# A change to a kernel

A Trainium2 kernel in raw Bass. Each change is traced through the code before it is run; then its result is given, and at the end why.

## The inputs

From the reference program:

~~~python
D_MODEL = 1024
BATCH = 1
SEQ = 512
DEPTH = 1
N_META = 16
GLA_H = 4
GLA_DK = D_MODEL // 2 // GLA_H
GLA_DV = D_MODEL // GLA_H
GLA_LR = 16
GLA_TAU = 16.0
GLA_CHUNK = 64
DSA_H = 16
DSA_DH = D_MODEL // DSA_H
DSA_Q_LORA = D_MODEL // 4
DSA_KV_LAT = D_MODEL // 8
IDX_H = 8
IDX_D = 64
TOPK_MAX = 256
QBLK = 128
ML_H = 4
ML_DK = D_MODEL // 2 // ML_H
ML_DV = D_MODEL // ML_H
ML_CONV = 4
ML_CHUNK = 64
T5_BUCKETS = 32
T5_MAX_DIST = 128
D_FF = 4 * D_MODEL
EPS = 1e-6
NEG = -1e30
COL_SPLITS = (
    GLA_H * GLA_DK, GLA_H * GLA_DK, GLA_H * GLA_DV, GLA_H * GLA_DV, GLA_LR,
    DSA_Q_LORA, DSA_KV_LAT, IDX_D, IDX_H,
    ML_H * ML_DK, ML_H * ML_DK, ML_H * ML_DV, ML_H * ML_DV, ML_H, ML_H,
    D_MODEL, D_MODEL, D_MODEL,
)
N_COLS = sum(COL_SPLITS)
kernel_name = "hybrid_gla_dsa_mlstm_trunk"
~~~

The reference program's inputs, by name, type and shape:

~~~text
x: float32 [1, 512, 1024]
meta_tokens: float32 [16, 1024]
t5_bias: float32 [32, 16]
g_pre_mix: float32 [1, 1024]
w_in: float32 [1, 1024, 9696]
b_in: float32 [1, 9696]
w_gla_a2: float32 [1, 16, 512]
b_gla_a: float32 [1, 512]
g_gla_head: float32 [1, 256]
w_br_gla: float32 [1, 1024, 1024]
g_dsa_q: float32 [1, 256]
w_dsa_uq: float32 [1, 256, 2048]
w_idx_q: float32 [1, 256, 512]
g_dsa_kv: float32 [1, 128]
w_dsa_uv: float32 [1, 16, 128, 64]
idx_ln_g: float32 [1, 64]
idx_ln_b: float32 [1, 64]
w_br_dsa: float32 [1, 1024, 1024]
ml_conv: float32 [1, 4, 1024]
ml_f_bias: float32 [1, 4]
g_ml_head: float32 [1, 256]
w_br_ml: float32 [1, 1024, 1024]
w_out: float32 [1, 1024, 1024]
g_post_mix: float32 [1, 1024]
g_pre_mlp: float32 [1, 1024]
w_up: float32 [1, 1024, 4096]
w_down: float32 [1, 4096, 1024]
g_post_mlp: float32 [1, 1024]
~~~

## The kernel

This version passes the check below. Parts that the changes do not touch are left out, as marked.

~~~python
import concourse.bass as bass
from concourse import mybir
from contextlib import ExitStack
FP32 = mybir.dt.float32
F32R = mybir.dt.float32r
BF16 = mybir.dt.bfloat16
U32 = mybir.dt.uint32
ACT = mybir.ActivationFunctionType
ALU = mybir.AluOpType
D = 1024
SEQ = 512
META = 16
ALL = META + SEQ
HALF = ALL // 2
P = 128
KT = D // P
QT = SEQ // P
# ... lines 18 to 20 left out
DSA_H = 16
IDX_H = 8
# ... lines 23 to 27 left out
LPITCH = 656
# ... lines 29 to 31 left out
TILE_AT = [0, 112, 240, 368, 496]
TILE_ROWS = [112, 128, 128, 128, META]
TILE_KEYS = [128, 256, 384, 512, ALL]
BIAS_AT = [368, 256, 128, 0]
LEVELS = [64, 32, 16, 8, 4, 2, 1]
# ... lines 37 to 60 left out
COLUMNS = {"gq": C_GQ, "gk": C_GK, "gr": C_GR, "cq": C_CQ, "ckv": C_CKV, "ik": C_IK, "mq": C_MQ, "mk": C_MK,
           "mo": C_MO, "gate": C_GATE}
WIDTHS = {"ik": 64, "ig": 64, "ib": 64}
def row_sources(a, name, count, src):
    if name == "small":
        return [((0, 32 * n), a[src][0:1, c0:c0 + 32]) for n, c0 in enumerate(SMALL)]
    if name == "fb":
        return [((0, 64), a[src][0:1, 0:HEADS])]
    w = WIDTHS.get(name, P)
    if src == "ml_conv":
        return [((8 * k, 0), a[src][0, k:k + 1, :].rearrange("k (t p) -> (k t) p", p=P)) for k in range(4)]
    c0 = COLUMNS.get(name, 0)
    part = a[src][0, c0:c0 + count * w].rearrange("(t p) -> t p", p=w)
    if w == 64:
        return [((0, 0), part), ((0, 64), part)]
    return [((0, 0), part)]
# ... lines 77 to 83 stand in the diff
        self.kind, self.m, self.kt, self.both, self.rhs, self.off, self.width = kind, m, kt, both, rhs, off, width
def plan():
    chunks, tiles = [], {}
    state = {"done": 0, "slot": 0, "freed": [0, 0]}
    def tile(name, use, new=0, kind="F", **k):
        t = Tile(kind, **k)
        t.chunks = list(use)
# ... lines 91 to 101 left out
    def chunk(src, c0, ncol, kt=KT, k0=0, twice=False):
        chunks.append(dict(src=src, c0=c0, n=ncol, kt=kt, k0=k0, twice=twice, end=None))
        return len(chunks) - 1
    def feature(name, src, c0, m=P, kt=KT, both=False, twice=False, rhs="x"):
# ... lines 106 to 120 left out
    chunks.append(dict(src="w_in", c0=None, n=P, kt=KT, k0=0, twice=False, end=None))
    tile("small", [len(chunks) - 1], 1, both=True)
# ... lines 123 to 126 left out
    for m in range(4):
        tile(f"iq{m}", [c], int(m == 3), kind="F", m=P, kt=2, both=False, rhs="cq", off=m * P, width=512)
    latents = {}
    def query(h):
        if h // 4 not in latents:
            latents[h // 4] = chunk("w_dsa_uq", h // 4 * 512, 512, 2)
        tile(f"uq{h}", [latents[h // 4]], int(h % 4 == 3), kind="F", m=P, kt=2, both=False, rhs="cq", off=h % 4 * P, width=512)
    def gate(name):
        m = int(name[2:])
        feature(name, "w_in", (C_MO if name[:2] == "mo" else C_GATE + D) + m * P)
# ... lines 137 to 142 stand in the diff
        gate(name)
    for m in range(8):
        feature(f"yb{m}", "w_br_dsa", m * P, rhs="y")
    def gla(h):
        feature(f"gq{h}", "w_in", C_GQ + h * DK)
        feature(f"gk{h}", "w_in", C_GK + h * DK, both=True)
        tile(f"gg{h}", [], 0, kind="G")
    def pairs(name, c0, h):
        for v in range(2):
            feature(f"{name}{2 * h + v}", "w_in", c0 + (2 * h + v) * P)
    def gates(name, c0, m0, m1):
# ... lines 154 to 214 left out
def build(nc, a, line, scratch, rows, out):
    chunks, real, tl = plan()
    ctx = ExitStack()
    with ctx:
        def sb(name, shape, dt=FP32):
            return ctx.enter_context(nc.sbuf_tensor(name, shape, dt))
        def sem(name):
            return ctx.enter_context(nc.semaphore(name))
        def region(offset, specs):
            with ExitStack() as r:
                if offset:
                    r.enter_context(nc.sbuf_tensor(f"below_{specs[0][0]}", [P, offset // 4], FP32))
                return [r.enter_context(nc.sbuf_tensor(n, sh, dt)) for n, sh, dt in specs]
# ... lines 228 to 230 left out
        ident = sb("ident", [P, P])
# ... lines 232 to 240 left out
        small = sb("small", [P, ALL])
# ... lines 242 to 245 left out
        YO = MIXO + KT * SEQ * 4
        LO = YO + DSA_H * SEQ * 4
        PTO = LO + 4 * ALL * 4
        KVO = PTO + (2 * QT + 1) * 2 * P * 4
        xh, xl, mix = region(XO, [("xh", [P, KT, ALL], F32R), ("xl", [P, KT, ALL], F32R), ("mix", [P, KT, SEQ], FP32)])
        rline, oh, t5 = region(MIXO, [("rline", [DSA_H, LPITCH], FP32), ("oh", [BUCKETS, LINE], FP32),
                                      ("t5", [BUCKETS, DSA_H], FP32)])
        (table, L, PT, PTm, kvT, kvn, kvm, keep, low, psm, prec, q4, qlat, S, top8, rl, wi, stage) = region(YO, [
            ("table", [P, DSA_H, SEQ], FP32), ("L", [P, 4, ALL], FP32), ("PT", [P, 2, QT, 2 * P], FP32),
            ("PTm", [META, 2 * P], FP32), ("kvT", [P, ALL], FP32), ("kvn", [P, QT, P], FP32),
            ("kvm", [META, P], FP32), ("keep", [P, QT, ALL], BF16), ("low", [P, 72], FP32), ("psm", [P, 72], FP32),
            ("prec", [P, 72], FP32), ("q4", [P, 2, P], FP32), ("qlat", [P, DSA_H, SEQ], FP32), ("S", [P, QT, ALL], FP32),
            ("top8", [P, 8], FP32), ("rl", [P, 2, ALL], FP32), ("wi", [P, QT, IDX_H], FP32), ("stage", [P, SEQ], FP32)])
        hold = nc.dram_tensor("hold", (KT, P, SEQ), FP32).ap()
# ... lines 260 to 267 stand in the diff
        rk, ckv, ki, sqk = region(SO, [("rk", [P, ALL], FP32), ("ckv", [P, ALL], FP32), ("ki", [P, ALL], FP32),
                                       ("sqk", [P, ALL], FP32)])
        rq, xc = region(SO + QT * ALL * 4 + 64, [("rq", [P, SEQ], FP32), ("xc", [P, ALL], FP32)])
        X, Xm, gbc, junk, brow, ss = region(QO, [
            ("X", [P, QT, D], FP32), ("Xm", [META, D], FP32), ("gbc", [P, D], FP32), ("junk", [P, D], FP32),
            ("brow", [NROW, P], FP32), ("ss", [P, QT + 1], FP32)])
        mixh, mixl = region(XO, [("mixh", [P, KT, SEQ], F32R), ("mixl", [P, KT, SEQ], F32R)])
        yh, yl = region(YO, [("yh", [P, KT, SEQ], F32R), ("yl", [P, KT, SEQ], F32R)])
        AO = YO + 2 * KT * SEQ * 4
        (sgate, gtmp, vb, qh, kh, vh, vm, AT, ATm, sqo, rso, on, km) = region(AO, [
# ... lines 278 to 312 left out
        PA = [ctx.enter_context(nc.psum_tensor(f"PA{i}", [P, 1024], FP32)) for i in range(2)]
# ... lines 314 to 317 left out
        def two(t, n=P):
# ... lines 319 to 324 left out
        raw_in = [sem(f"raw_in{i}") for i in range(NRAW)]
        hi_done, split_done, gemm_done = sem("hi_done"), sem("split_done"), sem("gemm_done")
        gfree = [sem(f"gfree{i}") for i in range(2)]
        act_c, dve_c, pool_c = sem("act_chain"), sem("dve_chain"), sem("pool_chain")
        row_zero, ld_rows, ld_line = sem("row_zero"), sem("ld_rows"), sem("ld_line")
        ld_x, ld_pre = [sem(f"ld_x{t}") for t in range(QT + 1)], sem("ld_pre")
        masks, f16_ok = sem("masks"), sem("first16_ok")
        col_ps, col_ok, ss_zero, rs_ok, xn_ok = sem("col_ps"), sem("col_ok"), sem("ss_zero"), sem("rs_ok"), sem("xn_ok")
        xt_ps, xh_ok, xl_ok = sem("xt_ps"), sem("xh_ok"), sem("xl_ok")
        line_ps, line_ok, table_in = sem("line_ps"), sem("line_ok"), sem("table_in")
        line_out, line_rep = sem("line_out"), sem("line_rep")
        cqsq, kvsq, xcsq, ssq_ps = sem("cqsq"), sem("kvsq"), sem("xcsq"), sem("ssq_ps")
        rq_ok, rk_ok, xc_ok = sem("rq_ok"), sem("rk_ok"), sem("xc_ok")
        cqs_ok, kvT_ok, kn_ok, kvn_ps, kvn_ok = sem("cqs_ok"), sem("kvT_ok"), sem("kn_ok"), sem("kvn_ps"), sem("kvn_ok")
        hold_out, ld_mo, mo_sig = sem("hold_out"), sem("ld_mo"), sem("mo_sig")
        q4_ok, tail_in, gb_sig = sem("q4_ok"), sem("tail_in"), sem("gb_sig")
# ... lines 341 to 347 stand in the diff
        km_ok, sum_sq, av_ps, av_sq, av_ss, av_rs, on_ok = sem("km_ok"), sem("sum_sq"), sem("av_ps"), sem("av_sq"), sem("av_ss"), sem("av_rs"), sem("on_ok")
        sg_ok, silu_ok, y_ok, gate_ok, mix_ok = sem("sg_ok"), sem("silu_ok"), sem("y_ok"), sem("gate_ok"), sem("mix_ok")
        ld_v, zpad, cv_ok, cs_ok, qk_ok = sem("ld_v"), sem("zpad"), sem("cv_ok"), sem("cs_ok"), sem("qk_ok")
        fa_ok, fl_ok, u_ok, M_ok, uT_ps, uT_ok = sem("fa_ok"), sem("fl_ok"), sem("u_ok"), sem("M_ok"), sem("uT_ps"), sem("uT_ok")
        rows_out, mb_ok, md_ok, em_in, em_ok = sem("rows_out"), sem("mb_ok"), sem("md_ok"), sem("em_in"), sem("em_ok")
        s_ps, w_ok, at_ok, dn_ok, dn_sq = sem("s_ps"), sem("w_ok"), sem("at_ok"), sem("dn_ok"), sem("dn_sq")
        ms_ok, ms_d, M_one = sem("ms_ok"), sem("ms_d"), sem("M_one")
        ld_h, ld_g, tok_done, o_ss, h_ok, n_ok = sem("ld_h"), sem("ld_g"), sem("tok_done"), sem("o_ss"), sem("h_ok"), sem("n_ok")
        nt_ps, nh_ok, nl_ok = sem("nt_ps"), sem("nh_ok"), sem("nl_ok")
        U_ok, uh_ok, ul_ok, fin, out_done = sem("U_ok"), sem("uh_ok"), sem("ul_ok"), sem("fin"), sem("out_done")
# ... lines 358 to 364 stand in the diff
            return max(g + 1 - 2 * NHEADS2, 0)
        def pt_a_after(g):
            return g + 1 + (g == TAIL)
        def pairs_of(t, g):
            return t.rearrange("p (s n) -> p s n", s=2)[:, :, 0:TILE_ROWS[g // NHEADS2]]
        @block.sync
        def _(sp):
            for t in range(QT):
                sp.dma_start(X[:, t, :], a["x"][0, t * P:(t + 1) * P, :]).then_inc(ld_x[t], 16)
                if t == 0:
                    sp.dma_start(gbc[:, :], a["g_pre_mix"].broadcast_to([P, D])).then_inc(ld_pre, 16)
            sp.dma_start(Xm[:, :], a["meta_tokens"]).then_inc(ld_x[QT], 16)
            for c in real:
                if c["r"] == NRAW:
                    sp.wait_ge(row_zero, 1)
# ... lines 380 to 387 left out
                if c["r"] >= NRAW:
                    sp.wait_ge(split_done, c["r"] - NRAW + 1)
                if c["r"] == 4:
                    sp.wait_ge(line_ok, 1)
                    sp.dma_start(line, rline[:, 0:LINE]).then_inc(line_out, 16)
                if c["r"] == 6:
                    sp.wait_ge(line_out, 16)
                    sp.dma_start(scratch[:, :, 0:LINE], line.unsqueeze(0).broadcast_to([P, DSA_H, LINE])).then_inc(line_rep, 16)
                if c["r"] == 14:
# ... lines 397 to 402 stand in the diff
                                     a["w_in"][0, :, c0:c0 + 32].rearrange("(k p) n -> p k n", p=P)).then_inc(raw_in[c["raw"]], 16)
                    continue
                src = a[c["src"]][0, c["k0"] * P:(c["k0"] + c["kt"]) * P, c["c0"]:c["c0"] + c["n"]]
                src = src.rearrange("(k p) n -> p k n", p=P)
                w = c["n"] * (2 if c["twice"] else 1)
                dst = wraw[:, c["raw"], 0:c["kt"] * w].rearrange("p (k n) -> p k n", n=w)
                for rep in range(w // c["n"]):
                    sp.dma_start(dst[:, :, rep * c["n"]:(rep + 1) * c["n"]], src).then_inc(raw_in[c["raw"]], 16)
                if c["src"] == "w_down" and c["c0"] == 0 and c["k0"] == 0:
                    sp.wait_ge(h_ok, 2 * QT)
                    sp.dma_start(gains[:, 0, :], a["g_post_mlp"].broadcast_to([P, D])).then_inc(ld_g, 16)
            for t in range(QT):
                for hf in range(2):
                    sp.wait_ge(fin, 2 * t + hf + 1)
                    sp.dma_start(out[0, t * P:(t + 1) * P, hf * SEQ:(hf + 1) * SEQ],
                                 hres[:, t, hf * SEQ:(hf + 1) * SEQ]).then_inc(out_done, 16)
            sp.wait_ge(out_done, 16 * 2 * QT)
        @block.gpsimd
        def _(pool):
            nc.gpsimd.memset(ident[:, :], 0.0).then_inc(pool_c, 1)
# ... lines 423 to 432 left out
            nc.gpsimd.tensor_copy(identb[:, :], ident[:, :]).then_inc(masks, 1)
            nc.gpsimd.tensor_scalar(later_big[:, :], later_neg[:, :], -1.0, 1.0, ALU.mult, ALU.mult).then_inc(masks, 1)
# ... lines 435 to 441 left out
            for l, B in enumerate(LEVELS):
                v = lm[:, l, :].rearrange("p (n b) -> p n b", b=B)
                nc.gpsimd.affine_select(out=v, in_=v, compare_op=ALU.is_ge, fill=0.0, base=B - 1,
                                        pattern=[[2 * B, 64 // B], [0, B]], channel_multiplier=-1).then_inc(masks, 1)
            nc.gpsimd.tensor_copy(sel[:, :].rearrange("p (h q) -> p h q", q=META),
                                  ident[0:META, 0:META].unsqueeze(1).broadcast_to([META, IDX_H, META])).then_inc(masks, 1)
            pool.wait_ge(masks, 3 + len(LEVELS))
# ... lines 449 to 457 stand in the diff
                nc.gpsimd.tensor_scalar(hi, src, 1.0, 1.0, ALU.mult, ALU.mult).then_inc(hi_done, 1)
                pool.wait_ge(hi_done, c["r"] + 1)
                for at in range(0, n, PIECE):
                    to = min(at + PIECE, n)
                    part = nc.gpsimd.tensor_tensor(lo[:, at:to], src[:, at:to], hi[:, at:to].bitcast(FP32), ALU.subtract)
                part.then_inc(split_done, 1)
        @block.scalar
        def _(act):
# ... lines 466 to 472 left out
            def inv_root(t, src, width, wait=False, add=True):
# ... lines 474 to 479 left out
            def whole(name):
                act.wait_ge(gfree[tl[name].slot], tl[name].freed)
# ... lines 482 to 491 left out
            def input_high(t):
                if t == QT:
                    act.wait_ge(xt_ps, KT + 1)
                    nc.scalar.activation(xh[:, :, 0:META], GP[1][:, 0:KT * META].rearrange("p (k m) -> p k m", m=META),
                                         ACT.Copy).then_inc(xh_ok, 1)
                    act.wait_ge(xh_ok, KT + 1)
                    nc.scalar.activation(xm[:, :, 0:META], xh[:, :, 0:META].bitcast(FP32), ACT.Copy).then_inc(xh_ok, 1)
                    return
                for hf in range(2):
                    act.wait_ge(xt_ps, 2 * t + hf + 1)
                    nc.scalar.activation(xh[:, 4 * hf:4 * hf + 4, META + t * P:META + (t + 1) * P],
                                         bank(2 * (t % 2) + hf).rearrange("p (f n) -> p f n", n=P), ACT.Copy).then_inc(xh_ok, 1)
            input_norm(0)
            for t in range(1, QT):
                input_norm(t)
                input_high(t - 1)
                if t == 3:
                    act.wait_ge(line_ps, 1)
                    nc.scalar.activation(rline[:, 0:LINE], GP[0][0:DSA_H, 0:LINE], ACT.Copy, scale=-1.0).then_inc(line_ok, 1)
# ... lines 511 to 515 left out
            def gate_b(m):
                nc.scalar.activation(mix[:, m, :], ready(f"gb{m}")[:, 0:SEQ], ACT.Identity, bias=cc("gate", 8 + m)).then_inc(gfree[tl[f"gb{m}"].slot], 1)
            for k in range(2):
                nc.scalar.activation(cq[:, k, :], ready(f"cq{k}")[:, 0:SEQ], ACT.Identity, bias=cc("cq", k)).then_inc(gfree[tl[f"cq{k}"].slot], 1)
# ... lines 520 to 522 left out
            nc.scalar.activation(two(ki), halves(ready("ik")), ACT.Identity, bias=cc("ik")).then_inc(gfree[tl["ik"].slot], 1)
            act.wait_ge(ssq_ps, 1)
            inv_root(rq[:, :], PA[0][:, 0:SEQ], 2 * P).then_inc(rq_ok, 1)
            nc.scalar.activation(two(small), halves(ready("small")), ACT.Identity, bias=cc("small")).then_inc(gfree[tl["small"].slot], 1)
            act.wait_ge(xc_ok, 1)
            nc.scalar.activation(sqk[:, :], xc[:, :], ACT.Square).then_inc(xcsq, 1)
            nc.scalar.activation(two(ckv), halves(ready("ckv")), ACT.Identity, bias=cc("ckv")).then_inc(gfree[tl["ckv"].slot], 1)
            act.wait_ge(ssq_ps, 3)
            inv_root(two(rk), halves(PA[1]), P).then_inc(rk_ok, 1)
            whole("ckv")
# ... lines 533 to 535 left out
            inv_root(two(rk), halves(PA[1]), P).then_inc(rk_ok, 1)
            act.wait_ge(line_out, 16)
            gate_b(0)
            gate_b(1)
            act.wait_ge(kvn_ps, 1)
            nc.scalar.activation(kvn[:, :, :], PA[0][:, 0:QT * P].rearrange("p (t c) -> p t c", t=QT), ACT.Copy).then_inc(kvn_ok, 1)
# ... lines 542 to 549 stand in the diff
                nc.scalar.activation(stage[:, :], ready(f"mo{m}")[:, 0:SEQ], ACT.Identity, bias=cc("mo", m)).then_inc(gfree[tl[f"mo{m}"].slot], 1)
            def hold_away(m):
                whole(f"mo{m}")
                act.dma_start(hold[m], stage[:, :]).then_inc(hold_out, 16)
            def query(h):
# ... lines 555 to 561 stand in the diff
                    act.wait_ge(sc_acc, v - 1)
# ... lines 563 to 572 stand in the diff
                whole(f"uq{h}")
            nc.scalar.activation(q4[:, :, :].rearrange("p s (h q) -> p (s h) q", q=META), qlat[:, :, TILE_AT[QT]:SEQ],
                                 ACT.Copy).then_inc(q4_ok, 1)
            def exps(v):
                i = v // DSA_H
                r, w = TILE_ROWS[i] if i < QT else P, TILE_KEYS[i]
                act.wait_ge(lg_mn, v + 1)
                nc.scalar.activation(Ls(v)[0:r, 0:w], Ls(v)[0:r, 0:w], ACT.Exp, bias=low[0:r, v:v + 1], scale=-1.0,
# ... lines 581 to 583 left out
            for g in range(GROUPS):
# ... lines 585 to 588 left out
                if i == 0:
                    nc.scalar.activation(pairs_of(PT[:, g % 2, 0, :], g), pairs_of(PA[1][:, 0:2 * P], g), ACT.Copy).then_inc(pt_a, 1)
                else:
                    nc.scalar.activation(PT[:, g % 2, 0:2, :], PA[1][:, 0:4 * P].rearrange("p (j n) -> p j n", j=2),
                                         ACT.Copy).then_inc(pt_a, 1)
                if g == TAIL:
                    nc.scalar.activation(PTm[:, :], GP[1][0:META, SEQ:SEQ + 2 * P], ACT.Copy).then_inc(pt_a, 1)
# ... lines 596 to 598 left out
                if g % 2 and g // 2 < len(GROUP_FILL):
                    name = GROUP_FILL[g // 2]
                    gate_b(int(name[2:])) if name[:2] == "gb" else hold_in(int(name[2:]))
                if g % 2 == 0 and 0 < g // 2 <= len(GROUP_FILL) and GROUP_FILL[g // 2 - 1][:2] == "mo":
                    hold_away(int(GROUP_FILL[g // 2 - 1][2:]))
                act.wait_ge(pv_ps, g + 1)
                if g < TAIL:
                    nc.scalar.activation(qlat[:, h:h + 2, TILE_AT[i]:TILE_AT[i + 1]], pairs_of(GP[g % 2][:, SEQ:SEQ + 2 * P], g),
                                         ACT.Copy).then_inc(ol_ev, 1)
# ... lines 608 to 623 stand in the diff
            for m in range(KT):
                whole(f"gb{m}")
                nc.scalar.activation(mix[:, m, :], mix[:, m, :], ACT.Sigmoid).then_inc(gb_sig, 1)
            lnexp()
            act.wait_ge(yl_b, KT)
            act.dma_start(a2[32:32 + META, :], a["w_gla_a2"][0]).then_inc(ld_a, 16)
            act.dma_start(vb[:, :], a["b_in"][0:1, C_GV:C_GV + D].broadcast_to([P, D])).then_inc(ld_a, 16)
            def gate_of(h):
# ... lines 632 to 635 left out
                nc.scalar.activation(two(gch), halves(ps), ACT.Abs, bias=cc("a2", h)).then_inc(gg_a, 1)
# ... lines 637 to 639 left out
            def level(h, l):
                k = len(LEVELS) * h + l
                act.wait_ge(lv_w, k + 1)
                nc.scalar.activation(E[:, :], E[:, :], ACT.Exp, scale=1.0 / 16.0).then_inc(lv_e, 1)
            def off(h):
# ... lines 645 to 648 left out
                nc.scalar.activation(QQ[:, :], g0[:, META:ALL], ACT.Exp, scale=1.0 / 16.0).then_inc(od_e, 1)
                nc.scalar.activation(gf[:, :], g0[:, META - 1::P], ACT.Exp, scale=1.0 / 16.0).then_inc(od_e, 1)
                seq(nc.scalar.activation(gt[:, :], g0[:, META - 1::P], ACT.Copy, scale=1.0 / 16.0))
                nc.scalar.activation(KHt[:, 0:META], g0[:, 0:META], ACT.Exp, bias=gt[:, 0:1], scale=-1.0 / 16.0).then_inc(od_e, 1)
                for j in range(3):
                    nc.scalar.activation(KHt[:, META + j * P:META + (j + 1) * P], g0[:, META + j * P:META + (j + 1) * P],
                                         ACT.Exp, bias=gt[:, j + 1:j + 2], scale=-1.0 / 16.0).then_inc(od_e, 1)
            def off_out(h):
                if h:
                    act.wait_ge(av_ps, h)
                for q, j in enumerate([2, 1, 0]):
                    act.wait_ge(od_ps, 4 * h + q + 1)
                    w = SEQ - P * (j + 1)
                    nc.scalar.activation(AT[:, j, P:P + w], bank(q)[:, 0:w], ACT.Copy).then_inc(od_ev, 1)
                act.wait_ge(od_ps, 4 * h + 4)
                nc.scalar.activation(ATm[:, :], bank(3)[0:2 * META, :], ACT.Copy).then_inc(od_ev, 1)
# ... lines 665 to 668 left out
            def raw(h, v):
# ... lines 670 to 673 left out
                nc.scalar.activation(gtmp[:, v, :], ps[:, 0:SEQ], ACT.Identity, bias=cc("gr", m)).then_inc(gfree[tl[f"gr{m}"].slot], 1)
# ... lines 675 to 681 left out
            def gate_in(name, at, m):
                ps = ready(f"{name}{m}")
                nc.scalar.activation(gate_store(m), ps[:, 0:SEQ], ACT.Identity, bias=cc("gate", at + m)).then_inc(gfree[tl[f"{name}{m}"].slot], 1)
# ... lines 685 to 689 left out
            def high_parts(base, h):
                for v in range(2):
                    m = 2 * h + v
                    act.wait_ge(y_ok, base + m + 1)
                    nc.scalar.activation(yh[:, m, :], on[:, v, :], ACT.Copy).then_inc(ms_ok, 1)
# ... lines 695 to 775 left out
            def decay(h, j):
# ... lines 777 to 779 left out
                if j < QT - 1:
                    nc.scalar.activation(Wd[:, j % 2, P:SEQ - j * P], Mb[:, (j + 1) * P:SEQ], ACT.Exp, bias=uT[:, j, h:h + 1],
                                         scale=-1.0).then_inc(w_ok, 1)
# ... lines 783 to 882 left out
            def hidden_high(k):
# ... lines 884 to 886 left out
                nc.scalar.activation(uh[:, k % 4, :], U[:, k % FT, :], ACT.Copy).then_inc(uh_ok, 1)
            for m in range(FT):
                ps = ready(f"up{m}")
                nc.scalar.activation(U[:, m, :], ps[:, 0:SEQ], ACT.Relu).then_inc(gfree[tl[f"up{m}"].slot], 1)
# ... lines 891 to 901 left out
        def _(dve):
# ... lines 903 to 911 left out
            def whole(name):
                dve.wait_ge(gfree[tl[name].slot], tl[name].freed)
            def twice(out_, meta, signal):
                nc.vector.tensor_copy(out_.rearrange("p (a b) -> p a b", a=2),
                                      meta.unsqueeze(1).broadcast_to([meta.shape[0], 2, META])).then_inc(signal, 1)
            tt, ts, stt = nc.vector.tensor_tensor, nc.vector.tensor_scalar, nc.vector.scalar_tensor_tensor
# ... lines 918 to 925 left out
            def input_scaled(t):
                dve.wait_ge(rs_ok, t + 1)
                dve.wait_ge(ld_x[t], 16)
                if t == QT:
                    stt(Xm[:, :], Xm[:, :], ss[0:META, QT:QT + 1], gbc[0:META, :], ALU.mult, ALU.mult).then_inc(xn_ok, 1)
                else:
                    stt(X[:, t, :], X[:, t, :], ss[:, t:t + 1], gbc[:, :], ALU.mult, ALU.mult).then_inc(xn_ok, 1)
# ... lines 933 to 953 left out
            nc.vector.tensor_copy(col[:, :], PA[1][:, 0:NROW]).then_inc(col_ok, 1)
            dve.wait_ge(col_ok, 1)
            dve.wait_ge(rq_ok, 1)
            for k in range(2):
                seq(stt(cq[:, k, :], cq[:, k, :], cc("dq", k), rq[:, :], ALU.mult, ALU.mult))
# ... lines 959 to 961 left out
            whole("ik")
            stt(two(xc), halves(PA[0]), -1.0 / P, two(ki), ALU.mult, ALU.add).then_inc(xc_ok, 1)
            dve.wait_ge(rk_ok, 1)
            dve.wait_ge(xc_ok, 1)
            seq(stt(kn[:, :], xc[:, :], cc("ig"), rk[:, :], ALU.mult, ALU.mult))
# ... lines 967 to 973 stand in the diff
                sc = S[0:n_, i - 1, 0:w]
                for r in rounds:
                    if r == 0:
                        seq(tt(S[0:n_, i - 1, own], S[0:n_, i - 1, own], later_neg[0:n_, META:META + n_], ALU.add))
                    if r < TOPK // 8:
                        seq(nc.vector.max(top8[0:n_, :], sc))
                        seq(nc.vector.match_replace(sc, top8[0:n_, :], sc, MARK))
# ... lines 981 to 989 stand in the diff
                if h == 0:
                    ts(S[0:n_, i - 1, 0:w], rl[0:n_, v % 2, 0:w], wi[0:n_, i - 1, h:h + 1], None, ALU.mult).then_inc(sc_acc, 1)
                else:
                    dve.wait_ge(sc_acc, v)
                    stt(S[0:n_, i - 1, 0:w], rl[0:n_, v % 2, 0:w], wi[0:n_, i - 1, h:h + 1], S[0:n_, i - 1, 0:w],
                        ALU.mult, ALU.add).then_inc(sc_acc, 1)
                if v >= IDX_H:
# ... lines 997 to 1007 stand in the diff
                if v >= 6:
                    dve.wait_ge(pt_ps, v // 2 - 2)
                if i < QT:
                    r, w = TILE_ROWS[i], TILE_KEYS[i]
                    lg, bias = bank(v % 2)[0:r, 0:w], table[0:r, h, BIAS_AT[i]:BIAS_AT[i] + w]
                else:
                    dve.wait_ge(tail_in, 16 * DSA_H)
                    r, w = P, ALL
                    lg, bias = PA[0][:, 0:w], table4[:, h, :]
                nc.vector.tensor_tensor_reduce(out=Ls(v)[0:r, 0:w], in0=lg, in1=bias, scale=1.0, scalar=3e38, op0=ALU.add,
                                               op1=ALU.min, accum_out=low[0:r, v:v + 1]).then_inc(lg_mn, 1)
            def normalised(g):
# ... lines 1020 to 1023 left out
                for v in (2 * g, 2 * g + 1):
                    ts(Ls(v)[0:r, 0:w], Ls(v)[0:r, 0:w], prec[0:r, v:v + 1], None, ALU.mult).then_inc(p_nrm, 1)
# ... lines 1026 to 1028 left out
            for g in range(GROUPS):
# ... lines 1030 to 1032 left out
                if i >= 2:
# ... lines 1034 to 1036 left out
                    nc.vector.tensor_copy(PT[:, g % 2, 2:2 + n_, :],
                                          PA[1][:, SEQ:SEQ + n_ * 2 * P].rearrange("p (j n) -> p j n", j=n_)).then_inc(pt_d, 1)
# ... lines 1039 to 1043 left out
            for m in range(KT):
                dve.wait_ge(yh_b, m + 1)
                tt(yl[:, m, :], PA[m % 2][:, 0:SEQ], yh[:, m, :].bitcast(FP32), ALU.subtract).then_inc(yl_b, 1)
            for m in range(KT):
                dve.wait_ge(gb_sig, m + 1)
                tt(mix[:, m, :], mix[:, m, :], ready(f"yb{m}")[:, 0:SEQ], ALU.mult).then_inc(gfree[tl[f"yb{m}"].slot], 1)
# ... lines 1050 to 1054 left out
            def values(name, h, part):
                if part < 2:
                    t = tl[f"{name}{h}{'AB'[part]}"]
                    ps = ready(f"{name}{h}{'AB'[part]}")
                    tt(vh[:, h % 2, 2 * part:2 * part + 2, :], ps[:, 0:2 * DV].rearrange("p (t n) -> p t n", t=2),
                       vb[:, h * DV:(h + 1) * DV].unsqueeze(1).broadcast_to([P, 2, DV]), ALU.add).then_inc(gfree[t.slot], 1)
# ... lines 1061 to 1063 left out
                stt(vm[:, h % 2, :], vb[0:2 * META, h * DV:(h + 1) * DV], first16[:, :], ps[0:2 * META, 0:DV], ALU.mult, ALU.add).then_inc(gfree[tl[f"{name}{h}M"].slot], 1)
            def q_in(h):
                ts(qh[:, h % 2, :], ready(f"gq{h}")[:, 0:SEQ], cc("gq", h), DK ** -0.5, ALU.add, ALU.mult).then_inc(gfree[tl[f"gq{h}"].slot], 1)
            def k_in(h):
                ts(two(kh[:, h % 2, :]), halves(ready(f"gk{h}")), cc("gk", h), None, ALU.add).then_inc(gfree[tl[f"gk{h}"].slot], 1)
            def forget(h):
# ... lines 1070 to 1072 left out
                ts(two(g0), halves(ps), cc("a2", h), 0.0, ALU.add, ALU.min).then_inc(gfree[tl[f"gg{h}"].slot], 1)
# ... lines 1074 to 1376 left out
        def _(pe):
            mm = nc.tensor.matmul
            def rhs(kind, k):
                if kind == "x":
                    return xh[:, k, META:ALL], xl[:, k, META:ALL]
                h_, l_ = {"cq": (cqh, cql), "y": (yh, yl), "n": (nh, nl)}[kind]
                return h_[:, k, :], l_[:, k, :]
            def gemm(name, part=None):
                t = tl[name]
                if part != 1:
                    if t.need:
                        pe.wait_ge(gfree[t.slot], t.need)
                    for c in t.chunks:
                        pe.wait_ge(split_done, chunks[c]["r"] + 1)
                ps = GP[t.slot]
                if t.kind == "F":
                    s0 = chunks[t.chunks[0]]["hl"]
                    for k in (range(t.kt) if part is None else range(part * t.kt // 2, (part + 1) * t.kt // 2)):
                        w = slice(k * t.width + t.off, k * t.width + t.off + t.m)
                        ah, al = rhs(t.rhs, k)
                        for p_, (wt, av, hx) in enumerate([(whi, ah, xh), (whi, al, xl), (wlo, ah, xh)]):
                            st, sp_ = (k == 0 and p_ == 0), (k == t.kt - 1 and p_ == 2)
                            if t.both:
                                for b in range(2):
                                    ins = mm(ps[0:t.m, b * SEQ:b * SEQ + HALF], wt[:, s0, w],
                                             hx[:, k, b * HALF:(b + 1) * HALF], start=st, stop=sp_)
                            else:
                                ins = mm(ps[0:t.m, 0:SEQ], wt[:, s0, w], av, start=st, stop=sp_)
                elif t.kind in ("V", "VM"):
                    s0 = chunks[t.chunks[0]]["hl"]
                    if t.kind == "VM":
                        for k in range(KT):
                            w = slice(k * P, (k + 1) * P)
                            mm(ps[0:2 * META, 0:DV], xm[:, k, :], whi[:, s0:s0 + 2, w], start=(k == 0), stop=False)
                            ins = mm(ps[0:2 * META, 0:DV], xm[:, k, :], wlo[:, s0:s0 + 2, w], start=False, stop=(k == KT - 1))
                    tokens = [] if t.kind == "VM" else [0, 1] if part is None else [part]
                    for i in tokens:
                        tok = slice(META + (t.off + i) * P, META + (t.off + i + 1) * P)
                        o_ = ps[:, i * DV:(i + 1) * DV]
                        for k in range(KT):
                            for p_, (at_, wt) in enumerate([(xh, whi), (xh, wlo), (xl, whi)]):
                                ins = mm(o_, at_[:, k, tok], wt[:, s0:s0 + 2, k * P:(k + 1) * P],
                                         start=(k == 0 and p_ == 0), stop=(k == KT - 1 and p_ == 2))
                else:
                    h = int(name[2:])
                    for b in range(2):
                        ins = mm(ps[:, b * SEQ:b * SEQ + HALF], a2[32:32 + META, h * DK:(h + 1) * DK],
                                 small[32:32 + META, b * HALF:(b + 1) * HALF],
                                 start=True, stop=True)
                if part != 0:
                    ins.then_inc(gemm_done, 1)
# ... lines 1428 to 1444 left out
            pe.wait_ge(masks, 1)
# ... lines 1446 to 1458 left out
            def evacuated(*names):
                for nm in names:
                    pe.wait_ge(gfree[tl[nm].slot], tl[nm].freed)
# ... lines 1462 to 1469 left out
            nc.tensor.transpose(PA[1][:, 0:NROW], brow[:, :], ident[0:NROW, 0:NROW]).then_inc(col_ps, 1)
# ... lines 1471 to 1482 left out
            gemm("ckv")
            pe.wait_ge(xcsq, 1)
            pe.wait_ge(col_ok, 1)
            summed(PA[1], sqk)
            gemm("gb0")
            pe.wait_ge(kvsq, 1)
            pe.wait_ge(rk_ok, 1)
            summed(PA[1], sqk)
            gemm("gb1")
            pe.wait_ge(kvT_ok, 1)
            pe.wait_ge(xc_ok, 1)
# ... lines 1494 to 1527 stand in the diff
                if i:
                    pe.wait_ge(keep_ok, i)
                if v >= 2:
                    pe.wait_ge(lg_mn, v - (i < QT))
                if i < QT:
                    r, w = TILE_ROWS[i], TILE_KEYS[i]
                    drop = keep[:, i - 1, 0:w] if i else later_big[0:r, 0:w]
                    mm(bank(v % 2)[0:r, 0:w], qlat[:, h, TILE_AT[i]:TILE_AT[i + 1]], kvT[:, 0:w], start=True, stop=False)
                    ins = mm(bank(v % 2)[0:r, 0:w], identb[0:r, 0:r], drop, start=False, stop=True)
# ... lines 1537 to 1544 left out
            for g in range(GROUPS):
# ... lines 1546 to 1573 left out
                o_ = GP[g % 2][:, SEQ:SEQ + 2 * P]
                if g < TAIL:
                    for j in range(blocks):
                        ins = mm(pairs_of(o_, g), kvn[:, j, :], pairs_of(PT[:, g % 2, j, :], g), start=(j == 0), stop=(j == i))
                else:
                    for j in range(blocks):
# ... lines 1580 to 1592 stand in the diff
            pe.wait_ge(yl_b, KT)
            gemm("yb0", 1)
            for m in range(1, KT):
                gemm(f"yb{m}")
            pe.wait_ge(ld_a, 32)
            def level(h, l):
                k = 8 * h + l
                if l < len(LEVELS):
# ... lines 1601 to 1622 left out
            def squares(k):
                pe.wait_ge(sum_sq, k + 1)
                mm(bank(2), ones[:, :], sqo[:, 0, :], start=True, stop=True).then_inc(av_ss, 1)
            for nm in ("gq0", "gk0", "gg0", "gv0A", "gv0B", "gv0M"):
                gemm(nm)
            for h in range(HEADS):
# ... lines 1629 to 1662 left out
                mm(bank(3)[0:2 * META, :], km[:, h % 2, :], QQ[:, :], start=True, stop=True).then_inc(od_ps, 1)
# ... lines 1664 to 1795 left out
def kernel(**inputs):
# ... lines 1797 to 1809 left out
    scratch = nc.dram_tensor("line_rows", (P, DSA_H, LPITCH), FP32).ap()
# ... lines 1811 to 1815 left out
~~~

## The check

Each version is built for the chip and then run in the instruction-level simulator with its race detector on. The run must end, and the outputs must be finite and agree with the reference within bounds. A version can fail by a data race, a semaphore race, a deadlock, NaN or inf, wrong values, a read of memory that it has not written, or a refusal by the build. The simulator fills memory that was never written with NaN and refuses most reads of bytes that still belong to an earlier tile.

## Change 1, to the kernel above

~~~diff
--- before.py
+++ after.py
@@ -77,7 +77,8 @@
 NROWDMA = 29
 SMALL = [C_IW, C_GA, C_MI, C_MF]
 SCORE_FILL = {1: ["uq4"], 3: ["uq5"], 5: ["uq6"], 7: ["uq7"], 9: ["uq8", "mo0"], 11: ["uq9"], 13: ["uq10"], 15: ["uq11"],
-              17: ["uq12", "mo1"], 19: ["uq13"], 21: ["uq14"], 23: ["uq15"], 25: ["mo2"], 29: ["mo3"]}
+              17: ["uq12", "mo1"], 19: ["uq13"], 21: ["uq14"], 23: ["uq15", "mo2"]}
+TAIL_FILL = ["mo3"]
 GROUP_FILL = ["gb2", "gb3", "gb4", "gb5", "gb6", "gb7", "mo4", "mo5", "mo6", "mo7"]
 class Tile:
     def __init__(self, kind, m=P, kt=KT, both=False, rhs="x", off=0, width=P):
@@ -137,6 +138,8 @@
     for v in SCORE_FILL:
         for name in SCORE_FILL[v]:
             query(int(name[2:])) if name[:2] == "uq" else gate(name)
+    for name in TAIL_FILL:
+        gate(name)
     for h in range(4):
         query(h)
     for name in GROUP_FILL:
@@ -260,8 +263,10 @@
         (table4,) = region(YO, [("table4", [P, 2, ALL], FP32)])
         QO = KVO + (ALL + QT * P + P) * 4 + QT * ALL * 2 + 3 * 72 * 4 + 2 * P * 4
         SO = QO + DSA_H * SEQ * 4
-        (uvp,) = region(SO, [("uvp", [P, DSA_H, P], FP32)])
-        (kn,) = region(LO, [("kn", [P, ALL], FP32)])
+        (uvw,) = region(SO, [("uvw", [P, DSA_H, 64], FP32)])
+        kn, hsel, qmask, wtail, qtail = region(LO, [
+            ("kn", [P, ALL], FP32), ("hsel", [IDX_H, P], FP32), ("qmask", [P, META], FP32), ("wtail", [P, META], FP32),
+            ("qtail", [P, IDX_H // 2 * META], FP32)])
         cq, sq = region(QO + 4 * SEQ * 4, [("cq", [P, 2, SEQ], FP32), ("sq", [P, 2, SEQ], FP32)])
         cqh, cql = region(PTO, [("cqh", [P, 2, SEQ], F32R), ("cql", [P, 2, SEQ], F32R)])
         (qi,) = region(QO, [("qi", [P, 4, SEQ], FP32)])
@@ -341,7 +346,8 @@
         sc_ps, sc_rl, sc_acc, keep_ok = sem("sc_ps"), sem("sc_rl"), sem("sc_acc"), sem("keep_ok")
         lg_ps, lg_mn, p_exp, p_nrm = sem("lg_ps"), sem("lg_mn"), sem("p_exp"), sem("p_nrm")
         pt_ps, pt_a, pt_d, pv_ps, ol_ev = sem("pt_ps"), sem("pt_a"), sem("pt_d"), sem("pv_ps"), sem("ol_ev")
-        uv_zero, ld_uv, uv_ps, yh_b, yl_b = sem("uv_zero"), sem("ld_uv"), sem("uv_ps"), sem("yh_b"), sem("yl_b")
+        ld_uv, uv_ps, yh_b, yl_b = sem("ld_uv"), sem("uv_ps"), sem("yh_b"), sem("yl_b")
+        tail_sel, qtail_ok, wtail_ok, tw_ps, tw_rl, ts_ps, ts_ok = sem("tail_sel"), sem("qtail_ok"), sem("wtail_ok"), sem("tw_ps"), sem("tw_rl"), sem("ts_ps"), sem("ts_ok")
         ld_a, gla_c, gg_a, gg_l, G_ok = sem("ld_a"), sem("gla_consts"), sem("gg_a"), sem("gg_l"), sem("G_ok")
         lv_w, lv_e, lv_qk, lv_ps, lv_sel = sem("lv_w"), sem("lv_e"), sem("lv_qk"), sem("lv_ps"), sem("lv_sel")
         od_e, od_q, od_ps, od_ev = sem("od_e"), sem("od_q"), sem("od_ps"), sem("od_ev")
@@ -358,7 +364,9 @@
         block = ctx.enter_context(nc.Block())
         NHEADS2 = DSA_H // 2
         ROUNDS = TOPK // 8 + 1
+        SCORES = (QT - 1) * IDX_H
         WIO = 960
+        WTO = 704
         GROUPS = QT * NHEADS2 + 1
         TAIL = GROUPS - 1
         def pt_d_after(g):
@@ -397,6 +405,12 @@
                     sp.wait_ge(line_rep, 16)
                     sp.dma_start(table[:, :, :], bass.AP(tensor=scratch.tensor, offset=P - 1 + META,
                                                          ap=[[DSA_H * LPITCH - 1, P], [LPITCH, DSA_H], [1, SEQ]])).then_inc(table_in, 16)
+                if c is chunks[tl["yb0"].chunks[0]]:
+                    sp.wait_ge(lg_mn, 3 * DSA_H + 3)
+                    for h_ in range(DSA_H):
+                        sp.dma_start(table4[META * (h_ % 8):META * (h_ % 8 + 1), h_ // 8, :],
+                                     bass.AP(tensor=scratch.tensor, offset=h_ * LPITCH + META - 1,
+                                             ap=[[DSA_H * LPITCH - 1, META], [1, ALL]])).then_inc(tail_in, 16)
                 if c["c0"] is None:
                     for n_, c0 in enumerate(SMALL):
                         sp.dma_start(wraw[:, c["raw"], :].rearrange("p (k n) -> p k n", n=P)[:, :, 32 * n_:32 * n_ + 32],
@@ -449,9 +463,6 @@
             for c in real:
                 n = c["kt"] * c["n"] * (2 if c["twice"] else 1)
                 src, hi, lo = wraw[:, c["raw"], 0:n], whi[:, c["hl"], 0:n], wlo[:, c["hl"], 0:n]
-                if c is chunks[tl["yb4"].chunks[0]]:
-                    pool.wait_ge(keep_ok, QT)
-                    nc.gpsimd.memset(uvp[:, :, :], 0.0).then_inc(uv_zero, 1)
                 pool.wait_ge(raw_in[c["raw"]], c["load"])
                 if c["after"]:
                     pool.wait_ge(gemm_done, c["after"])
@@ -542,8 +553,6 @@
             nc.scalar.activation(kvm[:, :], PA[0][0:META, QT * P:(QT + 1) * P], ACT.Copy).then_inc(kvn_ok, 1)
             nc.scalar.activation(wi[:, 0:QT - 1, :], PA[0][:, WIO:WIO + (QT - 1) * IDX_H].rearrange("p (t h) -> p t h", h=IDX_H),
                                  ACT.Copy, scale=IDX_H ** -0.5).then_inc(kvn_ok, 1)
-            nc.scalar.activation(wi[0:META, QT - 1, :], PA[0][0:META, WIO + (QT - 1) * IDX_H:WIO + QT * IDX_H],
-                                 ACT.Copy, scale=IDX_H ** -0.5).then_inc(kvn_ok, 1)
             def hold_in(m):
                 if m:
                     act.wait_ge(hold_out, 16 * m)
@@ -555,7 +564,10 @@
                 nc.scalar.activation(qlat[:, h, :], ready(f"uq{h}")[:, 0:SEQ], ACT.Copy, scale=-float(P) ** -0.5).then_inc(gfree[tl[f"uq{h}"].slot], 1)
             for m in range(4):
                 nc.scalar.activation(qi[:, m, :], ready(f"iq{m}")[:, 0:SEQ], ACT.Copy, scale=0.125).then_inc(gfree[tl[f"iq{m}"].slot], 1)
-            for v in range(QT * IDX_H):
+            for m in range(4):
+                whole(f"iq{m}")
+            nc.scalar.activation(qtail[:, :].rearrange("p (k q) -> p k q", q=META), qi[:, :, TILE_AT[QT]:SEQ], ACT.Copy).then_inc(qtail_ok, 1)
+            for v in range(SCORES):
                 r, w = TILE_ROWS[1 + v // IDX_H], TILE_KEYS[1 + v // IDX_H]
                 act.wait_ge(sc_ps, v + 1)
                 if v >= 2:
@@ -563,10 +575,18 @@
                 nc.scalar.activation(rl[0:r, v % 2, 0:w], PA[v % 2][0:r, 0:w], ACT.Relu).then_inc(sc_rl, 1)
                 for name in SCORE_FILL.get(v, []):
                     query(int(name[2:])) if name[:2] == "uq" else hold_in(int(name[2:]))
-                for name in SCORE_FILL.get(v - 1, []):
+                for name in SCORE_FILL.get(v - 1, []) + (SCORE_FILL.get(v, []) if v == SCORES - 1 else []):
                     if name[:2] == "mo":
                         hold_away(int(name[2:]))
-            act.wait_ge(sc_ps, QT * IDX_H)
+            act.wait_ge(tw_ps, 1)
+            act.wait_ge(sc_acc, SCORES - 1)
+            nc.scalar.activation(rl[:, 0, :], PA[0][:, 0:ALL], ACT.Relu).then_inc(tw_rl, 1)
+            for name in TAIL_FILL:
+                hold_in(int(name[2:]))
+            act.wait_ge(ts_ps, 1)
+            nc.scalar.activation(S[0:META, QT - 1, :], PA[1][0:META, 0:ALL], ACT.Copy).then_inc(ts_ok, 1)
+            for name in TAIL_FILL:
+                hold_away(int(name[2:]))
             for h in range(4):
                 query(h)
             for h in range(DSA_H):
@@ -608,16 +628,9 @@
                 else:
                     nc.scalar.activation(qlat[:, :, TILE_AT[QT]:SEQ], GP[g % 2][:, SEQ:SEQ + 2 * P].rearrange("p (h q) -> p h q", q=META),
                                          ACT.Copy).then_inc(ol_ev, 1)
-                if g == 3 * NHEADS2 + 1:
-                    act.wait_ge(lg_mn, 3 * DSA_H + 3)
-                    for h_ in range(DSA_H):
-                        act.dma_start(table4[META * (h_ % 8):META * (h_ % 8 + 1), h_ // 8, :],
-                                      bass.AP(tensor=scratch.tensor, offset=h_ * LPITCH + META - 1,
-                                              ap=[[DSA_H * LPITCH - 1, META], [1, ALL]])).then_inc(tail_in, 16)
                 if g == TAIL - 2:
-                    act.wait_ge(uv_zero, 1)
-                    act.dma_start(uvp[:, 0::2, 0:64], a["w_dsa_uv"][0, 0::2].rearrange("h c d -> c h d")).then_inc(ld_uv, 16)
-                    act.dma_start(uvp[:, 1::2, 64:P], a["w_dsa_uv"][0, 1::2].rearrange("h c d -> c h d")).then_inc(ld_uv, 16)
+                    act.wait_ge(keep_ok, QT)
+                    act.dma_start(uvw[:, :, :], a["w_dsa_uv"][0].rearrange("h c d -> c h d")).then_inc(ld_uv, 16)
             for m in range(KT):
                 act.wait_ge(uv_ps, m + 1)
                 nc.scalar.activation(yh[:, m, :], PA[m % 2][:, 0:SEQ], ACT.Copy).then_inc(yh_b, 1)
@@ -967,7 +980,15 @@
             ts(kn[:, :], kn[:, :], cc("ib"), None, ALU.add).then_inc(kn_ok, 1)
             dve.wait_ge(rk_ok, 2)
             stt(kvT[:, :], ckv[:, :], cc("dkv"), rk[:, :], ALU.mult, ALU.mult).then_inc(kvT_ok, 1)
-            dve.wait_ge(kvn_ok, 4)
+            dve.wait_ge(masks, 3 + len(LEVELS))
+            nc.vector.tensor_copy(hsel[:, :].rearrange("h (two k q) -> h two k q", two=2, q=META),
+                                  ident[0:IDX_H, 0:IDX_H].rearrange("h (k two) -> h two k", two=2).unsqueeze(3).broadcast_to([IDX_H, 2, IDX_H // 2, META])).then_inc(tail_sel, 1)
+            nc.vector.tensor_reduce(out=qmask[:, :], in_=ident[:, :].rearrange("p (m q) -> p q m", q=META),
+                                    axis=mybir.AxisListType.X, op=ALU.add).then_inc(tail_sel, 1)
+            dve.wait_ge(kvn_ps, 1)
+            dve.wait_ge(tail_sel, 2)
+            stt(wtail[:, :], PA[0][:, WTO:WTO + META], IDX_H ** -0.5, qmask[:, :], ALU.mult, ALU.mult).then_inc(wtail_ok, 1)
+            dve.wait_ge(kvn_ok, 3)
             def topk(i, rounds):
                 n_, w = TILE_ROWS[i], TILE_KEYS[i]
                 own = slice(w - n_, w)
@@ -981,9 +1002,9 @@
                     if r == TOPK // 8:
                         seq(ts(keep[0:n_, i - 1, 0:w], sc, MARK / 2, BIG, ALU.is_gt, ALU.mult))
                         tt(keep[0:n_, i - 1, own], keep[0:n_, i - 1, own], later_big[0:n_, META:META + n_], ALU.max).then_inc(keep_ok, 1)
-            dve.wait_ge(masks, 2)
-            beside = [(1, r) for r in range(ROUNDS)] + [(2, r) for r in range((QT - 1) * IDX_H - ROUNDS)]
-            for v in range(QT * IDX_H):
+            order = [(t, r) for t in range(1, QT + 1) for r in range(ROUNDS)]
+            beside, rest = order[:SCORES - IDX_H], order[SCORES - IDX_H:]
+            for v in range(SCORES):
                 i, h = 1 + v // IDX_H, v % IDX_H
                 n_, w = TILE_ROWS[i], TILE_KEYS[i]
                 dve.wait_ge(sc_rl, v + 1)
@@ -997,11 +1018,11 @@
                     tile_, r = beside[v - IDX_H]
                     dve.wait_ge(sc_acc, tile_ * IDX_H)
                     topk(tile_, [r])
-            dve.wait_ge(sc_acc, QT * IDX_H)
+            dve.wait_ge(sc_acc, SCORES)
+            dve.wait_ge(ts_ok, 1)
             dve.wait_ge(table_in, 16)
-            rest = [(2, r) for r in range((QT - 1) * IDX_H - ROUNDS, ROUNDS)] + [(t, r) for t in (3, 4) for r in range(ROUNDS)]
             def ranked_after(g):
-                return 2 * g if g < 16 else 32 + g - 16
+                return 3 * g if g < 8 else 24 + 2 * (g - 8) if g < 16 else 40 + g - 16
             def logits(v):
                 i, h = v // DSA_H, v % DSA_H
                 dve.wait_ge(lg_ps, v + 1)
@@ -1494,34 +1515,49 @@
             evacuated("small")
             for t in range(QT):
                 nc.tensor.transpose(PA[0][:, t * P:(t + 1) * P], kvT[:, t * P:(t + 1) * P], ident[:, :])
-                n_ = TILE_ROWS[t + 1]
-                nc.tensor.transpose(PA[0][0:n_, WIO + t * IDX_H:WIO + (t + 1) * IDX_H],
-                                    small[0:IDX_H, (t + 1) * P:(t + 1) * P + n_], ident[0:IDX_H, 0:IDX_H])
+                if t < QT - 1:
+                    nc.tensor.transpose(PA[0][:, WIO + t * IDX_H:WIO + (t + 1) * IDX_H],
+                                        small[0:IDX_H, (t + 1) * P:(t + 2) * P], ident[0:IDX_H, 0:IDX_H])
+            pe.wait_ge(tail_sel, 1)
+            mm(PA[0][:, WTO:WTO + META], hsel[:, :], small[0:IDX_H, SEQ:ALL], start=True, stop=True)
             nc.tensor.transpose(PA[0][0:META, QT * P:(QT + 1) * P], kvT[:, QT * P:ALL], ident[:, :]).then_inc(kvn_ps, 1)
             pe.wait_ge(cqs_ok, 1)
             for m in range(4):
                 gemm(f"iq{m}")
             pe.wait_ge(kn_ok, 1)
-            pe.wait_ge(kvn_ok, 4)
+            pe.wait_ge(kvn_ok, 3)
+            pe.wait_ge(wtail_ok, 1)
             pe.wait_ge(rk_ok, 2)
             for m in range(4):
                 evacuated(f"iq{m}")
-            for v in range(QT * IDX_H):
+            for v in range(SCORES):
                 i, h = 1 + v // IDX_H, v % IDX_H
                 n_, w = TILE_ROWS[i], TILE_KEYS[i]
                 if v >= 2:
                     pe.wait_ge(sc_rl, v - 1)
                 r = slice(64 * (h % 2), 64 * (h % 2) + 64)
-                for c0 in range(0, w, SEQ):
-                    ins = mm(PA[v % 2][0:n_, c0:min(c0 + SEQ, w)], qi[r, h // 2, TILE_AT[i]:TILE_AT[i] + n_],
-                             kn[r, c0:min(c0 + SEQ, w)], start=True, stop=True)
-                ins.then_inc(sc_ps, 1)
+                mm(PA[v % 2][0:n_, 0:w], qi[r, h // 2, TILE_AT[i]:TILE_AT[i] + n_],
+                   kn[r, 0:w], start=True, stop=True).then_inc(sc_ps, 1)
                 for name in SCORE_FILL.get(v, []):
                     gemm(name)
+            pe.wait_ge(sc_rl, SCORES - 1)
+            pe.wait_ge(qtail_ok, 1)
+            for c in (slice(0, SEQ), slice(SEQ, ALL)):
+                for s_ in range(2):
+                    r = slice(64 * s_, 64 * s_ + 64)
+                    ins = mm(PA[0][r, c], qtail[r, :], kn[r, c], start=True, stop=True)
+            ins.then_inc(tw_ps, 1)
+            for name in TAIL_FILL:
+                gemm(name)
+            pe.wait_ge(tw_rl, 1)
+            pe.wait_ge(sc_rl, SCORES)
+            for c in (slice(0, SEQ), slice(SEQ, ALL)):
+                ins = mm(PA[1][0:META, c], wtail[:, :], rl[:, 0, c], start=True, stop=True)
+            ins.then_inc(ts_ps, 1)
             for h in range(4):
                 gemm(f"uq{h}")
             evacuated(*[f"uq{h}" for h in range(DSA_H)])
-            pe.wait_ge(sc_rl, QT * IDX_H)
+            pe.wait_ge(ts_ok, 1)
             pe.wait_ge(masks, 3 + len(LEVELS))
             def logits(v):
                 i, h = v // DSA_H, v % DSA_H
@@ -1580,13 +1616,13 @@
                         mm(o_, kvn[:, j, :], PT[:, g % 2, j, :], start=(j == 0), stop=False)
                     ins = mm(o_, kvm[:, :], PTm[:, :], start=False, stop=True)
                 ins.then_inc(pv_ps, 1)
-            pe.wait_ge(ld_uv, 32)
+            pe.wait_ge(ld_uv, 16)
             pe.wait_ge(ol_ev, GROUPS)
             for m in range(KT):
                 if m >= 2:
                     pe.wait_ge(yl_b, m - 1)
                 for s_ in range(2):
-                    ins = mm(PA[m % 2][:, 0:SEQ], uvp[:, 2 * m + s_, :], qlat[:, 2 * m + s_, :], start=(s_ == 0), stop=(s_ == 1))
+                    ins = mm(PA[m % 2][64 * s_:64 * s_ + 64, 0:SEQ], uvw[:, 2 * m + s_, :], qlat[:, 2 * m + s_, :], start=True, stop=True)
                 ins.then_inc(uv_ps, 1)
             pe.wait_ge(yl_b, KT - 2)
             gemm("yb0", 0)
~~~

### Trace

1. The diff in order.
   - Plan: `SCORE_FILL` ends at 23, `TAIL_FILL` holds mo3.
   - Regions: `uvw` replaces `uvp` at SO. `hsel`, `qmask`, `wtail` and `qtail` follow `kn` at LO.
   - Semaphores: `uv_zero` goes, seven tail ones come. Constants: SCORES=24, WTO=704.
   - SP: the `table4` loads move here, before the yb0 chunk. Pool: the memset goes.
   - ACT: the second `wi` copy goes; `qtail`, a tail Relu and the S copy come. One `uvw` DMA replaces two.
   - DVE: masks wait, `hsel`, `qmask`, `wtail`, `order`, `ranked_after`.
   - PE: WTO matmul, 24 score steps, two tail matmul groups, uv matmuls into 64-partition halves.

2. Does the plan order match the queues? Before, the tile order was ..., uq15, mo2, mo3, uq0. It is now uq15, mo2, then mo3, uq0, so it is the same. PE issues uq15 and mo2 at v=23, mo3 after `tw_ps`, then uq0. ACT evacuates uq15, mo2, mo3, uq0. At v=23 the list for v-1=22 is empty, and the added `SCORE_FILL.get(v, [])` gives `hold_away(2)`. `hold_in(3)` then waits for `hold_out` 48, which mo0 to mo2 supply. The orders agree.

3. Who owns the LO bytes? The sizes are 2112+512+64+64+256=3008, inside L's 8448. `hsel` and `qmask` are written by DVE, `wtail` by DVE and `qtail` by ACT, each before its reader's wait. L is first written by DVE logits, after `dve.wait_ge(ts_ok, 1)`. `ts_ok` follows `ts_ps`, hence the last PE reads of kn, qtail and wtail. The printed aliases close this; lines 278 to 312 are left out.

4. Is the tail algebra the same? Column p of `hsel` is two*64+k*16+q and selects head 2k+two. PE places even heads (`s_`=0, rows 0:64 of qi) at partitions 0:64 and odd heads at 64:128, with row k*16+q inside. `qmask[p,q]` is the sum over m of ident[p,16m+q], which is 1 exactly when p%16==q. So `wtail[p,q]` is the weight of head(p) for token 512+q, times 8**-0.5. The `small[0:IDX_H, SEQ:ALL]` columns 512:528 are those the old t=3 transpose took. `wtail.T @ rl` sums eight heads per query, shape [16,528]. The values agree up to rounding.

5. PSUM around WTO. PA[0] bank 1 holds kvm at 512:640, wtail at 704:720 and wi at 960:984, all disjoint. `start=True` clears bits, not data, and nothing accumulates there. Now the readers: ACT after `kvn_ps` copies kvn (bank 0), then kvm and wi (bank 1). DVE after the same `kvn_ps` runs `stt(wtail, PA[0][:, WTO:...])` in bank 1. Nothing orders these reads against each other. The Trainium skill's PSUM page counts reads by two engines of one bank and quadrant as a collision when they fall together. As bytes they are disjoint and both are reads, so no data race exists between them. In time DVE has one short 16-element read right at `kvn_ps`, while ACT first copies 512 columns of bank 0; its bank 1 reads come later. On this schedule they most likely miss each other. This stays an open risk.

6. `tail_sel`: PE waits 1. The first increment is on the `hsel` copy and DVE is FIFO. DVE needs only kvT's inputs and masks 10. Pool's increments are identb, later_big, seven levels and sel, 10 in all. PE had to wait for `kvT_ok` anyway, so no cycle appears. `kvn_ok` now has three increments and both waits ask 3.

7. Score steps. For v=0, v=12 and v=23 the width is 256, 384 and 512, so one matmul per step fits one bank. Tail: PE waits `sc_rl` 23, so v=22's PA[0] has been read. The tail Relu waits `sc_acc` 23, so `rl` slot 0 is free. The PA[1] matmul waits `sc_rl` 24 and `tw_rl` 1. Logits wait `ts_ok` 1, so PA[0] and PA[1] are drained. ACT's sequence tw_ps, tw_rl, mo3, ts_ps mirrors PE's, with no cycle.

8. Do the two tail matmuls, row tiles 0 and 64, collide in one PA[0] bank? They write partitions 0:64 and 64:128, different quadrants. The PSUM page measures the error for row tiles in one bank × quadrant, though its vendor quote forbids the bank. A smaller risk remains.

9. `qtail` reads qi after `whole(iq0..3)`, columns 496:512. qi's bytes are later covered by qlat heads 0 to 3, which ACT writes after `ts_ps`. S[.,3] lies over `sqk`, whose last PE read precedes `kvn_ps`. Both accesses are ordered.

10. Ranking. TOPK is left out. The old `rest` formula suits ROUNDS near 17 (TOPK 128). Then `order` has 68 entries, `beside` 16 of tile 1, `rest` 52. Tile 1 ends at rest 1, tile 2 at 18, tile 3 at 35. `ranked_after` gives 3, 18, 40 at g=1, 6, 16, ahead of groups 8, 16 and 24. Tile 4 ends at 52, and `ranked_after(28)`=52, just where the old one reached its 44. The printed arithmetic holds; how it is consumed is left out.

11. SP now blocks before yb0 until `lg_mn` 51. That needs the uq and GROUP_FILL chunks, all earlier in the plan, so SP has already issued them. 51 covers tile 3 heads 0 to 2. `table4` spans 1056 words, heads 0, 1 and 32 words of 2, all read by then. The `scratch` fill was awaited at r==14. DVE's `tail_in` 256 is the full total of 16 DMAs.

12. uv: `uvw` (4096 bytes over S) is loaded after `keep_ok` 4, when no topk reads S. One DMA gives 16 and PE waits 16. The halves write partitions 0:64 and 64:128 by separate column tiles with full K, so all 128 rows are written, and no zero padding is needed. The removed memset loses no reader.

13. Weighing: every byte-level dependence followed has a wait, and counts and shapes agree. The riskiest new access is the DVE `wtail` read of PA[0] bank 1 beside ACT's reads. `kvn_ps` orders both after PE, and `wtail_ok` with `kvn_ok` 3 keeps PE's next writes off. Only a read-against-read bank check could object. The forecast is a pass, with a bank conflict as the main alternative.

Verdict before the run: it passes the check (chance of passing: 64 in 100).

### Result

The version failed with a data race.

~~~text
PsumBankConflict: PSUM bank conflict (core 0): DVE READ(PA0) and the earlier Activation READ(PA0) both use PSUM bank 5, partitions 0-31, and nothing orders them: the earlier instruction is Activation instruction #47 and engine DVE is only synchronized with Activation instructions through #42.
Prior Instruction I-2048 : ACT Activation out=[dt.float32@wi_set:[[32, 128], [1, 24]]] in=[dt.float32@PA0_set+960:[[1024, 128], [1, 24]], 0, 0.3535533905932738, 0] func=ActivationFunctionType.Copy  update:S[kvn_ok]++1
Current Instruction I-3601 : DVE TensorScalarPtr wait:S[tail_sel]>=2 out=[dt.float32@wtail_set:[[16, 128], [1, 16]]] in=[dt.float32@PA0_set+704:[[1024, 128], [1, 16]], 0.3535533905932738, dt.float32@qmask_set:[[16, 128], [1, 16]]] op0=AluOpType.mult reverse0=False op1=AluOpType.mult reverse1=False apply_transpose=False is_tensor_scalar_addr=False is_scalar_tensor_tensor=True is_tensor_tensor_scan=False negate_second_output=False  update:S[wtail_ok]++1
~~~

## Trying a fix

Step 5 found this. The DVE read at PA0+704 is the `wtail` `stt`; Activation #47 is the `wi` copy from PA0+960. Bank 5 is PA[0]'s second bank. DVE is synchronized only through #42, so it needs `kvn_ok` 3 before that read.

~~~diff
--- before.py
+++ after.py
@@ -987,7 +987,7 @@
                                     axis=mybir.AxisListType.X, op=ALU.add).then_inc(tail_sel, 1)
             dve.wait_ge(kvn_ps, 1)
+            dve.wait_ge(kvn_ok, 3)
             dve.wait_ge(tail_sel, 2)
             stt(wtail[:, :], PA[0][:, WTO:WTO + META], IDX_H ** -0.5, qmask[:, :], ALU.mult, ALU.mult).then_inc(wtail_ok, 1)
-            dve.wait_ge(kvn_ok, 3)
             def topk(i, rounds):
                 n_, w = TILE_ROWS[i], TILE_KEYS[i]
~~~

ACT's copies to `kvn`, `kvm` and `wi` give `kvn_ok` its three increments and wait only for `kvn_ps`, so DVE reads the bank after them and no cycle forms. PE still waits for `wtail_ok` before it rewrites PA[0]. No count or size changes. The remaining risk is a fault hidden behind this one, such as the two 64-row tail matmuls in one bank or the left-out ranking code. Chance of passing: 82 in 100.

The patched version passed the check.

The run confirms that waiting for `kvn_ok` 3 before the `wtail` read removes the conflict, and that neither risk named in the forecast stopped the check; the patched version was not run on a chip. The patch cures the fault and keeps every part of the change. It gives up only the overlap of the `wtail` `stt` with ACT's three copies. No other printed place needs the same mend.

## Why change 1 failed

The rule is in the message and in the Trainium skill's PSUM page. That page measured ScalarE and VectorE reads at disjoint columns of one bank and quadrant: overlapping in time, they raise `PSUM_COLLISION` and mostly return wrong data. On a chip this version can raise that error and read wrong values when the two reads overlap in time (not run). Before the change ACT alone read what PE had written to `PA[0]` by `kvn_ps`, the tail weights included, so no second engine read the bank beside it.

The trace in hindsight. Step 5 held the cause and let it go. It wrote "Nothing orders these reads against each other" and cited the page, then said "both are reads, so no data race exists between them". The result itself counts this PSUM bank conflict as a data race. It also leaned on "they most likely miss each other". That is a guess about timing, and an ordering check needs a wait. DVE's read follows `tail_sel` 2 as well as `kvn_ps`, so "right at `kvn_ps`" was not established.

The printed `kvn_ok` wait directly below the `stt` showed that the ordering came one line late. The kvm copy on partitions 0 to 15 was equally unordered with the read.

Step 13 named a bank conflict as the main alternative and still forecast a pass, though the page cited in step 5 applies that rule to reads. The risk in step 8, two row tiles writing different quadrants of one bank, is also in the patched version. The simulator accepts it, and that settles nothing about the chip.

To carry over. When a change adds a PSUM access on a second engine, compute the bank of every neighbouring access and require that waits order the two engines, directly or through another engine, in a shared bank and quadrant, even when both only read disjoint columns.
